# A change to a kernel

A Trainium2 kernel in raw Bass. Each change is traced through the code before it is run; then its result is given, and at the end why.

## The inputs

From the reference program:

~~~python
D_MODEL = 1024
BATCH = 1
SEQ = 1024
DEPTH = 1
DEC_BATCH = 8
DEC_SEQ = 8
PAST_LEN = 2048
PAGE_SIZE = 128
ATTN_HEADS = 8
HEAD_DIM = 64
ATTN_WIDTH = ATTN_HEADS * HEAD_DIM
N_KV_HEADS = 2
KV_GROUP = ATTN_HEADS // N_KV_HEADS
IDX_HEADS = 8
IDX_DIM = 64
INDEX_TOPK = 256
ROPE_THETA = 500000.0
Q_BLOCK = 128
CONV_CH = D_MODEL - ATTN_WIDTH
CONV_WIDTH = 31
D_FF = 4 * D_MODEL
RMS_EPS = 1e-6
LN_EPS = 1e-5
IN_SIZES = (ATTN_WIDTH, N_KV_HEADS * HEAD_DIM, N_KV_HEADS * HEAD_DIM,
            IDX_HEADS * IDX_DIM, IDX_DIM, IDX_HEADS, CONV_CH, CONV_CH)
D_IN = sum(IN_SIZES)
kernel_name = 'hymba_conformer_dsa_decoder_step'
_drawn_inputs = setup_inputs
def setup_inputs(seed: int = 0) -> dict:
    key = jax.random.key(seed)
    ks = jax.random.split(key, 24)
    n_pages = PAST_LEN // PAGE_SIZE
    n_used = DEC_BATCH * n_pages
    n_pool = n_used + n_used // 4
    nrm = jax.random.normal
    f32 = jnp.float32
    page_table = jax.random.permutation(ks[0], n_pool)[:n_used].reshape(DEC_BATCH, n_pages).astype(jnp.int32)
    return {
        'x_prompt': nrm(ks[1], (BATCH, SEQ, D_MODEL), f32),
        'x_sample': nrm(ks[2], (DEC_BATCH, DEC_SEQ, D_MODEL), f32),
        'cache_k': nrm(ks[3], (DEPTH, n_pool, PAGE_SIZE, N_KV_HEADS, HEAD_DIM), f32),
        'cache_v': nrm(ks[4], (DEPTH, n_pool, PAGE_SIZE, N_KV_HEADS, HEAD_DIM), f32),
        'cache_idx_k': nrm(ks[5], (DEPTH, n_pool, PAGE_SIZE, IDX_DIM), f32),
        'state_conv': 0.5 * nrm(ks[6], (DEPTH, DEC_BATCH, CONV_WIDTH - 1, CONV_CH), f32),
        'page_table': page_table,
        'norm_mix_pre': 1.0 + 0.05 * nrm(ks[7], (DEPTH, D_MODEL), f32),
        'w_in': nrm(ks[8], (DEPTH, D_MODEL, D_IN), f32) * D_MODEL ** -0.5,
        'conv_dw_w': nrm(ks[9], (DEPTH, CONV_WIDTH, CONV_CH), f32) * CONV_WIDTH ** -0.5,
        'conv_dw_b': 0.02 * nrm(ks[10], (DEPTH, CONV_CH), f32),
        'conv_ln_g': 1.0 + 0.05 * nrm(ks[11], (DEPTH, CONV_CH), f32),
        'conv_ln_b': 0.02 * nrm(ks[12], (DEPTH, CONV_CH), f32),
        'w_out': nrm(ks[13], (DEPTH, ATTN_WIDTH + CONV_CH, D_MODEL), f32) * (ATTN_WIDTH + CONV_CH) ** -0.5,
        'norm_mix_post': 1.0 + 0.05 * nrm(ks[14], (DEPTH, D_MODEL), f32),
        'norm_mlp_pre': 1.0 + 0.05 * nrm(ks[15], (DEPTH, D_MODEL), f32),
        'w_up': nrm(ks[16], (DEPTH, D_MODEL, D_FF), f32) * D_MODEL ** -0.5,
        'w_down': nrm(ks[17], (DEPTH, D_FF, D_MODEL), f32) * D_FF ** -0.5,
        'norm_mlp_post': 1.0 + 0.05 * nrm(ks[18], (DEPTH, D_MODEL), f32),
    }
def setup_inputs(seed=0):
    import zlib
    import numpy as np
    out = dict(_drawn_inputs(seed))
    spreads = {}
    factors = {'conv_ln_b': 3.777}
    for name, (base, spread) in spreads.items():
        noise = np.random.default_rng([zlib.crc32(name.encode()), seed]).standard_normal(out[name].shape)
        drawn = base * np.exp(spread * noise) if base else spread * noise
        out[name] = __import__('jax').numpy.asarray(drawn.astype(out[name].dtype))
    for name, factor in factors.items():
        out[name] = (out[name] * factor).astype(out[name].dtype)
    return out
~~~

## The kernel

This version passes the check below. Parts that the changes do not touch are left out, as marked.

~~~python
from contextlib import ExitStack
import numpy as np
import concourse.bass as bass
from concourse import mybir
F32 = mybir.dt.float32
BF16 = mybir.dt.bfloat16
U32 = mybir.dt.uint32
I32 = mybir.dt.int32
ALU = mybir.AluOpType
ACT = mybir.ActivationFunctionType
AX_X = mybir.AxisListType.X
P = 128
D = 1024
KC = D // P
SEQ = 1024
NB = 8
NT = 8
T = SEQ + NB * NT
RT = SEQ // P + 1
PAST = 2048
PAGE = 128
NPG = PAST // PAGE
RUN = PAST // P
KEYS = PAST + NT
HD = 64
NH = 8
NKV = 2
GRP = NH // NKV
TOPK = 256
CCH = 512
CC = CCH // P
CW = 31
HIST = CW - 1
# ... lines 34 to 38 left out
BIG = 2.0 ** 100
LOW = -3.0e38
SCALE = HD ** -0.5
GRP_COLS = (512, HD + 2 * P + NH, 512)
GRP_OFF = (0, 512, 512 + GRP_COLS[1])
# ... lines 44 to 51 left out
SEL_BLOCKS = [i for i in range(SEQ // P) if P * (i + 1) > TOPK]
# ... lines 53 to 58 left out
MK_OFF = [P * (i * (i + 1) // 2) for i in range(SEQ // P)]
# ... lines 60 to 62 left out
PH = 8
CG = P // PH
NCG = CC * PH
XP = (HIST + 2 + SEQ) // PH
XS = (HIST + 2 + NT) // PH
XT = XP + NB * XS
XRUN = XT - XS + 1
XO = T // PH
STEPS = 5
CONV_BANK = 3
NSET = len(SEL_BLOCKS) + 1
def build(nc, a, out):
    with ExitStack() as whole:
        ps = whole.enter_context(nc.psum_tensor("ps", [P, 8, 512], F32))
        bank = [ps[:, i, :] for i in range(8)]
        def sb_in(stack, name, shape, dt=F32):
            return stack.enter_context(nc.sbuf_tensor(name, shape, dt))
        def sem(name):
# ... lines 81 to 87 stand in the diff
        m["page_rep"] = sb_in(whole, "page_rep", [P, 2 * NB], I32)
        m["neghalf"] = sb_in(whole, "neghalf", [P, 1])
        with ExitStack() as qkv:
# ... lines 91 to 98 left out
            m["up"] = sb_in(qkv, "up", [P, NCG, XT])
            m["kT"] = sb_in(qkv, "kT", [P, T])
            m["v"] = sb_in(qkv, "v", [P, RT, P])
# ... lines 102 to 111 stand in the diff
                    phase_select(nc, s2, sem, sb_in, ps, bank, m, a, out)
            with ExitStack() as st:
                phase_attend(nc, st, sem, sb_in, ps, bank, m, a, out)
# ... lines 115 to 121 stand in the diff
    wi = sb_in(st, "wi", [P, RT, NH])
    XB = 3
# ... lines 124 to 135 left out
    bqi = sb_in(st, "bqi", [P, NPAIR, 2, NH, NT])
    wsel = sb_in(st, "wsel", [P, NPAIR, NB * NT])
    wtmp = sb_in(st, "wtmp", [P, NPAIR, NH])
# ... lines 139 to 145 stand in the diff
    scores = m["moT"][:, 0:CC, :].rearrange("p c t -> p (c t)")
    scoresS = m["scoresS"]
    room = m["moT"][:, CC:KC, :].rearrange("p c t -> p (c t)")
# ... lines 149 to 153 left out
    s_w = [sem(f"p_w{i}") for i in range(2)]
    s_sq = sem("p_sq")
    s_ms = sem("p_ms")
# ... lines 157 to 159 left out
    s_te = sem("p_te")
    s_z = sem("p_z")
    s_ze = sem("p_ze")
# ... lines 163 to 174 left out
    s_ke = sem("p_ke")
# ... lines 176 to 195 left out
    for kind, n in plan:
# ... lines 197 to 207 left out
    with nc.Block() as block:
        @block.sync
        def _(sp):
            w3 = a["w_rows"].rearrange("(k p) n -> p k n", p=P)
            sp.dma_start(x[:, 0, :], a["x"][0:P, :]).then_inc(s_x[0], 16)
            sp.dma_start(neghalf[:], a["neghalf"]).then_inc(s_first, 16)
            sp.dma_start(identf[:], a["identf"]).then_inc(s_first, 16)
# ... lines 215 to 225 stand in the diff
                sp.dma_start(x[0:n, i % XB, :], a["x"][i * P:i * P + n, :]).then_inc(s_x[i % XB], 16)
            for i in range(RT):
# ... lines 228 to 236 left out
        def _(pool):
# ... lines 238 to 271 left out
            def rotate(u):
                g, i = units[u]
                n, h = rows_of(i), ROT_HEADS[g]
                zz = z[0:n, u % 2, 0:h * HD].rearrange("p (h d) -> p h d", d=HD)
                x1, x2 = zz[:, :, 0:HALF], zz[:, :, HALF:ROT]
                cos = cs[0:n, 0, i, :].unsqueeze(1).broadcast_to([n, h, HALF])
                sin = cs[0:n, 1, i, :].unsqueeze(1).broadcast_to([n, h, HALF])
                t = [rt[0:n, u % 2, k, 0:h * HALF].rearrange("p (h d) -> p h d", d=HALF) for k in range(4)]
                pool.wait_ge(s_ze, u + 1)
                nc.gpsimd.tensor_tensor(t[0], x1, cos, ALU.mult).then_inc(s_ro, 1)
                nc.gpsimd.tensor_tensor(t[1], x2, sin, ALU.mult).then_inc(s_ro, 1)
                nc.gpsimd.tensor_tensor(t[2], x2, cos, ALU.mult).then_inc(s_ro, 1)
                nc.gpsimd.tensor_tensor(t[3], x1, sin, ALU.mult).then_inc(s_ro, 1)
                pool.wait_ge(s_ro, 5 * u + 4)
                nc.gpsimd.tensor_tensor(x1, t[0], t[1], ALU.subtract).then_inc(s_ro, 1)
                pool.wait_ge(s_ro, 5 * u + 5)
                nc.gpsimd.tensor_tensor(x2, t[2], t[3], ALU.add).then_inc(s_rot, 1)
# ... lines 289 to 301 left out
        def _(act):
# ... lines 303 to 309 left out
            def normalise(i):
                n = rows_of(i)
                act.wait_ge(s_rs, i + 1)
                nc.scalar.activation(x[0:n, i % XB, :], x[0:n, i % XB, :], ACT.Copy,
                                     scale=rstd[0:n, i:i + 1]).then_inc(s_xn, 1)
            def take_z(u):
                g, i = units[u]
                n = rows_of(i)
                act.wait_ge(s_z, u + 1)
# ... lines 319 to 322 left out
                src = bank[2 + u % 2]
                if g == 1:
                    nc.scalar.copy(m["v"][0:n, i, :], src[0:n, V0:V0 + P])
                    nc.scalar.copy(wi[0:n, i, :], src[0:n, W0:W0 + NH])
                nc.scalar.copy(z[0:n, u % 2, 0:GRP_COLS[g]], src[0:n, 0:GRP_COLS[g]]).then_inc(s_ze, 1)
# ... lines 328 to 334 stand in the diff
                    if n + 1 < RT:
# ... lines 336 to 356 left out
        def _(pe):
# ... lines 358 to 372 left out
            def project(u):
                g, i = units[u]
                n, w = rows_of(i), GRP_COLS[g]
                pe.wait_ge(s_w[g], 16)
                pe.wait_ge(s_te, turned[("x", i, 1)] + 1)
                if u >= 2:
# ... lines 379 to 385 stand in the diff
                n, e = rows_of(i), turned[("t", u)]
# ... lines 387 to 395 left out
            pe.wait_ge(s_te, W_EVENT)
# ... lines 397 to 422 left out
            pe.wait_ge(s_set, 2 + NPAIR)
            def head_sums(q):
# ... lines 425 to 430 left out
                last = nc.tensor.matmul(bank[c % 2][0:NB * NT, 0:n], wsel[:, pr, :], halves[:, q % 4, 0:n],
                                        start=(pr == 0), stop=(pr == NPAIR - 1))
                last.then_inc(s_sw, 1)
# ... lines 434 to 440 stand in the diff
                    head_sums(q - 1)
            head_sums(len(ssteps) - 1)
        @block.vector
        def _(dve):
            nc.vector.memset(kiL[HD:P, :].bitcast(F32), 0.0).then_inc(s_pad, 1)
            dve.wait_ge(s_first, 16 * 3)
            def take_x(i, half):
# ... lines 448 to 450 left out
                src = bank[e % 2].rearrange("p (c t) -> p c t", c=4)[:, :, 0:n]
# ... lines 452 to 483 left out
                    last = nc.vector.tensor_copy(m["kT"][:, cols], src[:, 1, :])
# ... lines 485 to 506 left out
            for k, (i, h) in enumerate(steps):
# ... lines 508 to 513 left out
                else:
                    dve.wait_ge(s_acc, k)
                    nc.vector.scalar_tensor_tensor(out=o, in0=relus[:, k % 2, 0:n], scalar=w, in1=o,
                                                   op0=ALU.mult, op1=ALU.add).then_inc(s_acc, 1)
# ... lines 518 to 522 left out
            for c, (s, n) in enumerate(key_chunks(KEYS)):
                dve.wait_ge(s_sw, NPAIR * (c + 1))
                if s < PAST:
                    nc.vector.tensor_copy(scoresS[:, s:s + n], bank[c % 2][0:NB * NT, 0:n]).then_inc(s_se, 1)
                else:
# ... lines 528 to 541 stand in the diff
    gate = stage[:, 0:768].rearrange("p (b t) -> p b t", b=2)
# ... lines 543 to 561 left out
    part = sb_in(st, "part", [P, 3, NSET], U32)
    count = sb_in(st, "count", [P, NSET])
# ... lines 564 to 573 stand in the diff
    s_c = sem("s_c")
    s_w = [sem(f"s_w{i}") for i in range(3)]
    s_h = sem("s_h")
    s_ho = sem("s_ho")
    s_dw = sem("s_dw")
    s_zero = sem("s_zero")
    s_eye = sem("s_eye")
    s_in = [sem(f"s_in{i}") for i in range(2)]
# ... lines 582 to 587 stand in the diff
    s_acnt = sem("s_acnt")
# ... lines 589 to 592 left out
    s_t = sem("s_t")
    s_tadd = sem("s_tadd")
    s_tr = sem("s_tr")
    s_te = sem("s_te")
    s_tq = sem("s_tq")
    s_tqe = sem("s_tqe")
    s_z = sem("s_z")
    s_ze = sem("s_ze")
    s_ro = sem("s_ro")
    s_rot = sem("s_rot")
    s_u = sem("s_u")
# ... lines 604 to 621 stand in the diff
        behind.setdefault(int((q + 1) * SIDE_PACE) + 1, []).append(q)
    q_behind = {int(len(uunits) * SIDE_PACE + 1.4 * (i + 1)) + 1: i for i in range(3)}
    HIST_BIT = 4
    NCB = -(-NCG // CONV_BANK)
    conv_groups = lambda k: range(CONV_BANK * k, min(CONV_BANK * (k + 1), NCG))
    HEV = 2
    with nc.Block() as block:
        @block.sync
# ... lines 630 to 640 stand in the diff
            sp.wait_ge(s_zero, 3)
            for s in range(PH):
                y0 = PH + 1 - s
                for q in range(PH):
                    sp.dma_start(dwp[s * CG:(s + 1) * CG, q * CC:(q + 1) * CC, y0:y0 + CW],
                                 a["dw"][q * CG:(q + 1) * CG, :, :]).then_inc(s_dw, 16)
            st_rows = a["state_conv"].rearrange("(b r) c -> b r c", b=NB)
            sp.dma_start(out["conv_s"][:, 0:HIST - NT, :], st_rows[:, NT:HIST, :]).then_inc(s_ho, 16)
            sp.wait_ge(s_um, len(uunits))
            sp.wait_ge(s_un, 1)
            sp.wait_ge(s_te, HEV)
            for q in range(PH):
                for s in range(PH):
                    rows, groups = slice(s * CG, (s + 1) * CG), slice(q * CC, (q + 1) * CC)
# ... lines 655 to 670 left out
            for i in range(2):
                sp.wait_ge(s_co[i], 16 * 4 * PH)
        @block.gpsimd
        def _(pool):
            nc.gpsimd.memset(usm[:], 0.0).then_inc(s_zero, 1)
# ... lines 676 to 682 stand in the diff
                pool.wait_ge(s_g, q + 1)
                wp = min(w, SEQ - t0)
# ... lines 685 to 693 left out
            pool.wait_ge(s_um, len(uunits))
# ... lines 695 to 699 left out
            def diagonal(g):
                if g >= 3:
                    pool.wait_ge(s_cg, g - 2)
                nc.gpsimd.tensor_tensor(wdiag[:, g % 3, :].rearrange("p (y c) -> p y c", c=CG),
# ... lines 704 to 714 stand in the diff
                cos = cs[0:n, 0, i, :].unsqueeze(1).broadcast_to([n, NH, HALF])
                sin = cs[0:n, 1, i, :].unsqueeze(1).broadcast_to([n, NH, HALF])
                t = [rt[0:n, i % 2, k, :].rearrange("p (h d) -> p h d", d=HALF) for k in range(4)]
                pool.wait_ge(s_ze, i + 1)
                if i >= 2:
                    pool.wait_ge(s_rot, i - 1)
                nc.gpsimd.tensor_tensor(t[0], x1, cos, ALU.mult).then_inc(s_ro, 1)
                nc.gpsimd.tensor_tensor(t[1], x2, sin, ALU.mult).then_inc(s_ro, 1)
                nc.gpsimd.tensor_tensor(t[2], x2, cos, ALU.mult).then_inc(s_ro, 1)
                nc.gpsimd.tensor_tensor(t[3], x1, sin, ALU.mult).then_inc(s_ro, 1)
                pool.wait_ge(s_ro, 5 * i + 4)
# ... lines 726 to 733 stand in the diff
                act.wait_ge(s_tr, e + 1)
                act.wait_ge(s_zero, 1)
                hb = NB // HEV
                src = bank[e].rearrange("p (c r) -> p c r", c=CC)[:, :, 0:hb * HIST].rearrange("p c (b r) -> p c b r", b=hb)
                dst = usm[:, :, :, e * hb * XS:(e + 1) * hb * XS].rearrange("p c s (b x) -> p c b x s", x=XS)
# ... lines 739 to 742 left out
                last.then_inc(s_te, 1)
            def take_turn(i):
                n = rows_of(i)
                act.wait_ge(s_tq, i + 1)
                nc.scalar.activation(m["qT"][:, :, i * P:i * P + n],
                                     bank[i % 2].rearrange("p (c t) -> p c t", c=4)[:, :, 0:n], ACT.Copy,
                                     scale=SCALE).then_inc(s_tqe, 1)
            def take_q(i):
                n = rows_of(i)
# ... lines 752 to 758 stand in the diff
                wp = min(w, SEQ - t0)
# ... lines 760 to 764 left out
                nc.scalar.copy(ua[:, q % 2, 0:w], bank[b0][:, 0:w]).then_inc(s_g, 1)
# ... lines 766 to 772 stand in the diff
            for it in range(BITS):
                act.wait_ge(s_cand, it + 1)
                for j in ACT_SETS:
                    n, sc, mk = sets[j]
                    last = nc.scalar.activation(mk, sc, ACT.Sign, bias=cand[0:n, j:j + 1].bitcast(F32),
                                                accum_out=count[0:n, j:j + 1])
# ... lines 779 to 786 left out
            act.wait_ge(s_tr, HEV + 1)
            nc.scalar.copy(tail[0:HIST, 0, :], bank[0][0:HIST, :]).then_inc(s_te, 1)
            act.wait_ge(s_tr, HEV + 2)
            nc.scalar.copy(tail[0:SROWS, 1, :], bank[1][0:SROWS, :]).then_inc(s_te, 1)
            for it in sorted(behind):
# ... lines 792 to 811 stand in the diff
                pe.wait_ge(s_h, 16)
                for e in range(HEV):
# ... lines 814 to 818 left out
            def turn_q(i):
                n = rows_of(i)
                pe.wait_ge(s_rot, i + 1)
                if i >= 2:
                    pe.wait_ge(s_tqe, i - 1)
                for c in range(GRP):
                    last = nc.tensor.transpose(bank[i % 2][:, c * P:c * P + n], z[0:n, i % 3, c * P:(c + 1) * P],
                                               identf[0:n, 0:n])
                last.then_inc(s_tq, 1)
            for q, (n, c) in enumerate(uunits):
                t0, w = TCH[n]
                pe.wait_ge(s_w[c // 2], 16)
                if q >= 3:
                    pe.wait_ge(s_g, q - 2)
# ... lines 833 to 839 stand in the diff
                    turn_history()
            def turn_new_rows():
                pe.wait_ge(s_um, len(uunits))
                pe.wait_ge(s_te, HEV)
                for c in range(CC):
                    last = nc.tensor.transpose(bank[0][0:HIST, c * P:(c + 1) * P], ulast[:, c, :], identf[:])
                last.then_inc(s_tr, 1)
# ... lines 847 to 887 stand in the diff
            for i in range(SEQ // P):
# ... lines 889 to 944 left out
            dve.wait_ge(s_cnt, counted[0])
# ... lines 946 to 951 left out
            thr = v[:].bitcast(F32)
            count_all(range(NSET), v, ALU.is_gt)
            dve.wait_ge(s_cnt, counted[0])
# ... lines 955 to 968 stand in the diff
                                             ALU.max).then_inc(s_t, 1)
                dve.wait_ge(s_t, 3 * q + 3)
# ... lines 971 to 990 stand in the diff
    kpT = sb_in(st, "kpT", [P, 2, PAST])
# ... lines 992 to 998 left out
    lnv = sb_in(st, "lnv", [P, 2, RT])
# ... lines 1000 to 1007 stand in the diff
    vpage = [vpage0, vpage1]
    prob = kpT[:].rearrange("p s n -> p (s n)")[:, 0:3 * SEQ].rearrange("p (s n) -> p s n", s=3)
# ... lines 1010 to 1018 left out
    s_z = sem("a_z")
# ... lines 1020 to 1023 left out
    s_m = sem("a_m")
    s_p = sem("a_p")
    s_t = sem("a_t")
    s_e = sem("a_e")
# ... lines 1028 to 1036 stand in the diff
    s_ke = sem("a_ke")
    s_ss = sem("a_ss")
# ... lines 1039 to 1054 left out
    s_dg = sem("a_dg")
# ... lines 1056 to 1060 left out
    NHD = len(heads)
    WIDE = 10
    turns, first_turn, wide_turn = [], [], []
# ... lines 1064 to 1070 left out
    head_turns = [[e for e, t in enumerate(turns) if t[0] == j and t[2]] for j in range(NHD)]
# ... lines 1072 to 1074 left out
    with nc.Block() as block:
        @block.sync
        def _(sp):
# ... lines 1078 to 1081 left out
        def _(pool):
            def load(cache, dst, b, s):
                pool.indirect_dma_start(out=dst, out_offset=None,
# ... lines 1085 to 1093 stand in the diff
            for b in range(4):
                load(a["cache_v"], vpage[b // 2][:, b % 2, :], b, s_vp[b // 2])
# ... lines 1096 to 1121 left out
        def _(act):
            def take_turn(e):
                j, b0, nb = turns[e]
                act.wait_ge(s_t, e + 1)
                if j >= 4:
                    act.wait_ge(s_o, j // 2 - 1)
                nc.scalar.copy(probT[:, j // 2 % 2, j % 2, b0:b0 + nb, :],
                               bank[4 + e % 2].rearrange("p (b t) -> p b t", t=P)[:, 0:nb, :]).then_inc(s_e, 1)
            def take_wide(r):
                act.wait_ge(s_t, wide_turn[r] + 1)
                if r >= 1:
                    act.wait_ge(s_am, r)
                nc.scalar.copy(rwide[:], bank[4 + wide_turn[r] % 2]).then_inc(s_e, 1)
            def query_high(r):
                i = heads[r * NH][0]
                if r >= 2:
                    act.wait_ge(s_s, NH * (r - 1))
                for kv in range(NKV):
# ... lines 1140 to 1161 stand in the diff
                if 1 <= j <= NHD:
                    for e in head_turns[j - 1]:
# ... lines 1164 to 1214 left out
        def _(pe):
            def scores(j):
                i, g, kv = heads[j]
# ... lines 1218 to 1229 stand in the diff
                pe.wait_ge(s_p, j + 1)
                for e in head_turns[j]:
                    _, b0, nb = turns[e]
# ... lines 1233 to 1237 left out
                    last.then_inc(s_t, 1)
            def values(pair):
                i, g, _ = heads[2 * pair]
# ... lines 1241 to 1250 left out
            def widen(r):
                e = wide_turn[r]
# ... lines 1253 to 1266 stand in the diff
                if 1 <= j <= NHD:
# ... lines 1268 to 1361 left out
            for k in range(NPAIR):
# ... lines 1363 to 1373 left out
                nc.tensor.transpose(bank[7][:, P:2 * P], aoS[:, k % 2, :], identf[:]).then_inc(s_sa, 1)
# ... lines 1375 to 1379 left out
        @block.vector
# ... lines 1381 to 1387 stand in the diff
                dve.wait_ge(s_o, GRP * (r + 1))
                nc.vector.tensor_tensor(moT[:, 0:GRP, i * P:(i + 1) * P],
                                        bank[6 + r % 2].rearrange("p (g t) -> p g t", t=P),
                                        rwide[:].rearrange("p (g t) -> p g t", t=P), ALU.mult).then_inc(s_am, 1)
            def query_low(r):
                i = heads[r * NH][0]
                for kv in range(NKV):
                    rows, low = slice(kv * HD, (kv + 1) * HD), slice((1 - kv) * HD, (2 - kv) * HD)
# ... lines 1396 to 1408 stand in the diff
                    n = P * (i + 1)
# ... lines 1410 to 1418 stand in the diff
                        c = j - NH
                        nc.vector.tensor_scalar(conv[:, c, :], conv[:, c, :], gvec[:, 2 * KC + c:2 * KC + c + 1], None,
                                                ALU.add).then_inc(s_cb, 1)
# ... lines 1422 to 1425 left out
            dve.wait_ge(s_z, 1)
            for kv in range(NKV):
                rows = slice(kv * HD, (kv + 1) * HD)
# ... lines 1429 to 1511 left out
def phase_out_mlp(nc, st, sem, sb_in, ps, bank, m, a, out):
    identf, moT, gvec, neghalf = m["identf"], m["moT"], m["gvec"], m["neghalf"]
# ... lines 1514 to 1516 left out
    NTC = len(TCH)
# ... lines 1518 to 1538 left out
    s_g = sem("o_g")
# ... lines 1540 to 1556 left out
    s_t = sem("o_t")
# ... lines 1558 to 1575 left out
    UPS, DNS = FG * NTC, KC * NTC
    UPG = 2 * FG
    NBK = 6
# ... lines 1579 to 1899 left out
    for pr in range(NB // 2):
# ... lines 1901 to 1972 left out
~~~

## The check

Each version is built for the chip and then run in the instruction-level simulator with its race detector on. The run must end, and the outputs must be finite and agree with the reference within bounds. A version can fail by a data race, a semaphore race, a deadlock, NaN or inf, wrong values, a read of memory that it has not written, or a refusal by the build. The simulator fills memory that was never written with NaN and refuses most reads of bytes that still belong to an earlier tile.

## Change 1, to the kernel above

~~~diff
--- before.py
+++ after.py
@@ -81,7 +81,6 @@
             return whole.enter_context(nc.semaphore(name))
         m = {}
         m["identf"] = sb_in(whole, "identf", [P, P])
-        m["identb"] = sb_in(whole, "identb", [P, P], BF16)
         m["moT"] = sb_in(whole, "moT", [P, KC, T])
         m["gvec"] = sb_in(whole, "gvec", [P, 2 * KC + CC * 3])
         m["page_row"] = sb_in(whole, "page_row", [P, NB], I32)
@@ -102,10 +101,16 @@
             m["maskS"] = sb_in(qkv, "maskS", [NB * NT, KEYS], BF16)
             m["rep"] = sb_in(qkv, "rep", [NB * NT, NB // 2, P])
             m["repb"] = sb_in(qkv, "repb", [NB * NT, NB // 2, P], BF16)
+            with ExitStack() as weights:
+                w0 = sb_in(weights, "w0", [P, KC, 512])
+            m["keys"] = sb_in(qkv, "keys", [P, 2 * NKV * SEQ], F32R)
+            m["kH"], m["kL"] = [m["keys"][:, i * NKV * SEQ:(i + 1) * NKV * SEQ].rearrange("p (k t) -> p k t", k=NKV)
+                                for i in range(2)]
             with ExitStack() as st:
                 m["hT"] = sb_in(st, "hT", [P, KC, T])
                 m["scoresS"] = sb_in(st, "scoresS", [NB * NT, KEYS])
-                m["wring"] = sb_in(st, "wring", [P, 2, KC, 512])
+                w1 = sb_in(st, "w1", [P, KC, 512])
+                m["w"] = [w0[:], w1[:]]
                 with ExitStack() as s2:
                     phase_project(nc, s2, sem, sb_in, ps, bank, m, a, out)
                 with ExitStack() as s2:
@@ -115,7 +120,7 @@
         with ExitStack() as st:
             phase_out_mlp(nc, st, sem, sb_in, ps, bank, m, a, out)
 def phase_project(nc, st, sem, sb_in, ps, bank, m, a, out):
-    identf, hT, wring, gvec, neghalf = m["identf"], m["hT"], m["wring"], m["gvec"], m["neghalf"]
+    identf, hT, wslot, gvec, neghalf = m["identf"], m["hT"], m["w"], m["gvec"], m["neghalf"]
     NPAIR = NB // 2
     qi2 = [m["qi_even"], m["qi_odd"]]
     kiH, kiL = m["kiH"], m["kiL"]
@@ -139,7 +144,7 @@
     wat = sb_in(st, "wat", [P, NPAIR])
     kiN = sb_in(st, "kiN", [P, NPAIR, NT])
     page_row = m["page_row"]
-    kiS = wring[:].rearrange("p s k n -> p (s k n)").rearrange("p (r n) -> p r n", r=NPAIR)
+    kiS = [wslot[pr // 2].rearrange("p k n -> p (k n)")[:, pr % 2 * PAST:(pr % 2 + 1) * PAST] for pr in range(NPAIR)]
     square = relus[:, 0, 0:D]
     halves = relus[:].rearrange("p a (h n) -> p (a h) n", h=2)
     wide = [ps[:, 4 + 2 * q:6 + 2 * q, :].rearrange("p b n -> p (b n)") for q in range(2)]
@@ -215,11 +220,11 @@
             sp.dma_start(gvec[:], a["gvec"]).then_inc(s_first, 16)
             for i in range(1, XB):
                 sp.dma_start(x[:, i, :], a["x"][i * P:(i + 1) * P, :]).then_inc(s_x[i], 16)
-            sp.dma_start(wring[:, 0, :, :], w3[:, :, 0:GRP_OFF[1]]).then_inc(s_w[0], 16)
+            sp.dma_start(wslot[0], w3[:, :, 0:GRP_OFF[1]]).then_inc(s_w[0], 16)
             for name, dst in (("cs", cs), ("lim", lim), ("limS", limS), ("rep", m["rep"]), ("repT", repT),
                               ("hsel", hsel)):
                 sp.dma_start(dst[:], a[name]).then_inc(s_const, 16)
-            sp.dma_start(wring[:, 1, :, 0:GRP_COLS[1]], w3[:, :, GRP_OFF[1]:GRP_OFF[2]]).then_inc(s_w[1], 16)
+            sp.dma_start(wslot[1][:, :, 0:GRP_COLS[1]], w3[:, :, GRP_OFF[1]:GRP_OFF[2]]).then_inc(s_w[1], 16)
             for i in range(XB, RT):
                 sp.wait_ge(s_tr, turned[("x", i - XB, 1)] + 1)
                 n = rows_of(i)
@@ -328,7 +333,7 @@
             def take_pages(e):
                 act.wait_ge(s_kt, e + 1)
                 pr, q = e // (NPG // 4), e % (NPG // 4)
-                nc.scalar.copy(kiS[:, pr, q * 512:(q + 1) * 512], bank[2 + e % 2]).then_inc(s_ke, 1)
+                nc.scalar.copy(kiS[pr][:, q * 512:(q + 1) * 512], bank[2 + e % 2]).then_inc(s_ke, 1)
             sum_squares(0)
             for kind, n in plan:
                 if kind == "x":
@@ -379,7 +384,7 @@
                     pe.wait_ge(s_ze, u - 1)
                 for k in range(KC):
                     last = nc.tensor.matmul(bank[2 + u % 2][0:n, 0:w], hT[:, k, i * P:i * P + n],
-                                            wring[:, g % 2, k, 0:w], start=(k == 0), stop=(k == KC - 1))
+                                            wslot[g % 2][:, k, 0:w], start=(k == 0), stop=(k == KC - 1))
                 last.then_inc(s_z, 1)
             def turn_z(u):
                 g, i = units[u]
@@ -434,7 +439,7 @@
             for q, (c, s, n, pr) in enumerate(ssteps):
                 k = len(steps) + q
                 pe.wait_ge(s_r, k - 3 if q >= 4 else len(steps))
-                keys = kiS[:, pr, s:s + n] if s < PAST else kiN[:, pr, :]
+                keys = kiS[pr][:, s:s + n] if s < PAST else kiN[:, pr, :]
                 nc.tensor.matmul(bank[4 + q % 4][:, 0:n], bqi[:, pr, :, :, :].rearrange("p a h t -> p (a h t)"),
                                  keys, start=True, stop=True).then_inc(s_s, 1)
                 if q >= 1:
@@ -528,14 +533,15 @@
                     nc.vector.tensor_tensor(scoresS[:, s:s + n], bank[c % 2][0:NB * NT, 0:n], limS[:],
                                             ALU.min).then_inc(s_se, 1)
 def phase_select(nc, st, sem, sb_in, ps, bank, m, a, out):
-    identf, hT, wring, gvec = m["identf"], m["hT"], m["wring"], m["gvec"]
+    identf, hT, wslot, gvec = m["identf"], m["hT"], m["w"], m["gvec"]
+    kT, kH, kL = m["kT"], m["kH"], m["kL"]
     moT, mask, maskS, scoresS = m["moT"], m["mask"], m["maskS"], m["scoresS"]
     up = m["up"]
     scores = moT[:, 0:CC, :].rearrange("p c t -> p (c t)")
     conv = moT[:, CC:KC, :]
     upr = conv.rearrange("p c t -> p (c t)")[:, 0:CC * PH * XP].rearrange("p (c s x) -> p c s x", c=CC, s=PH)
     usm = sb_in(st, "usm", [P, CC, PH, NB * XS])
-    wq = wring[:, 0, :, :]
+    wq = wslot[0]
     SROWS = NB * NT
     QC = GRP_COLS[2]
     stage = sb_in(st, "stage", [P, 3 * STEPS * P])
@@ -564,10 +570,10 @@
     keep = sb_in(st, "keep", [P, NSET], U32)
     keepf = sb_in(st, "keepf", [P, NSET])
     need = sb_in(st, "need", [P, NSET])
-    used = wring[:, 0, :, :].rearrange("p k n -> p (k n)")
+    used = wslot[1].rearrange("p k n -> p (k n)")
     order = used[:, 0:KEYS]
-    tie = [wring[:, 1, :, :].rearrange("p k n -> p (k n)")[:, b * KEYS:b * KEYS + KEYS // 2].bitcast(BF16)
-           for b in range(2)]
+    tie = [used[:, KEYS:KEYS + KEYS // 2].bitcast(BF16),
+           usm[:].rearrange("p c s x -> p (c s x)")[:, 0:KEYS // 2].bitcast(BF16)]
     sets = [(P, scores[:, SC_OFF[i]:SC_OFF[i] + P * (i + 1)], mask[:, MK_OFF[i]:MK_OFF[i] + P * (i + 1)])
             for i in SEL_BLOCKS] + [(SROWS, scoresS[:], maskS[:])]
     dve_sets = [j for j in range(NSET) if j not in ACT_SETS]
@@ -582,6 +588,8 @@
     s_dg = sem("s_dg")
     s_cg = sem("s_cg")
     s_ce = sem("s_ce")
+    s_ms = sem("s_ms")
+    s_kh = sem("s_kh")
     s_co = [sem(f"s_co{i}") for i in range(2)]
     s_init = sem("s_init")
     s_cnt = sem("s_cnt")
@@ -604,18 +612,29 @@
     s_g = sem("s_g")
     s_um = sem("s_um")
     s_un = sem("s_un")
+    EVENTS = [("q", 0), ("q", 1), ("q", 2), ("c", 0), ("q", 3), ("c", 1), ("q", 4), ("c", 2), ("c", 3), ("q", 5),
+              ("c", 4), ("c", 5), ("q", 6), ("c", 6), ("q", 7), ("c", 7), ("q", 8), ("c", 8), ("c", 9), ("c", 10)]
+    turn_after = {}
+    for e, (kind, i) in enumerate(EVENTS):
+        if kind == "q":
+            turn_after.setdefault(min(max(e + 2, 4), len(EVENTS) - 1), []).append(i)
     TIE_ORDER = [NSET - 1] + list(reversed(range(NSET - 1)))
-    def tie_parts(j):
+    def tie_sources(j):
         n, sc, mk = sets[j]
         if j < NSET - 1:
-            return [(slice(0, sc.shape[1]), mk, sc)]
-        past = lambda x: x[:, 0:PAST].rearrange("n (r p) -> n p r", r=RUN)
-        return [(slice(0, PAST), past(mk), past(sc)), (slice(PAST, KEYS), mk[:, PAST:], sc[:, PAST:])]
-    def shaped(j, x, s):
+            return [(slice(0, sc.shape[1]), sc)]
+        return [(slice(0, PAST), sc[:, 0:PAST].rearrange("n (r p) -> n p r", r=RUN)), (slice(PAST, KEYS), sc[:, PAST:])]
+    def tie_targets(j):
+        n, sc, mk = sets[j]
+        if j < NSET - 1:
+            return [(slice(0, sc.shape[1]), mk)]
+        return [(slice(0, PAST), mk[:, 0:PAST].rearrange("n (r p) -> n r p", r=RUN)), (slice(PAST, KEYS), mk[:, PAST:])]
+    def shaped(j, x, s, view):
         x = x[0:sets[j][0], s]
-        return x.rearrange("n (p r) -> n p r", r=RUN) if j == NSET - 1 and s.start == 0 else x
+        return x.rearrange(view, r=RUN) if j == NSET - 1 and s.start == 0 else x
     CONSTS = 6
     BITS = 31
+    COUNTS = BITS + 3
     uunits = [(n, c) for c in range(CC) for n in range(len(TCH))]
     behind = {}
     for q in range(len(uunits)):
@@ -630,11 +649,11 @@
         def _(sp):
             wr = a["w_rows"].rearrange("(k p) n -> p k n", p=P)
             wu = a["w_u"].rearrange("(k p) n -> p k n", p=P)
-            sp.dma_start(wring[:, 0, :, :], wu[:, :, 0:512]).then_inc(s_w[0], 16)
+            sp.dma_start(wslot[0], wu[:, :, 0:512]).then_inc(s_w[0], 16)
             for name, dst in (("bits", bits), ("allones", allones), ("start", start), ("goal", goal),
                               ("causal", causal), ("cs", cs)):
                 sp.dma_start(dst[:], a[name]).then_inc(s_c, 16)
-            sp.dma_start(wring[:, 1, :, :], wu[:, :, 512:1024]).then_inc(s_w[1], 16)
+            sp.dma_start(wslot[1], wu[:, :, 512:1024]).then_inc(s_w[1], 16)
             sp.dma_start(hist[:], a["state_conv"].rearrange("(s r) c -> r s c", s=2)).then_inc(s_h, 16)
             sp.wait_ge(s_u, len(uunits) // 2)
             sp.dma_start(wq, wr[:, :, GRP_OFF[2]:]).then_inc(s_w[2], 16)
@@ -676,7 +695,6 @@
             nc.gpsimd.memset(upr[:, :, :, 0:(HIST + 2) // PH], 0.0).then_inc(s_zero, 1)
             nc.gpsimd.memset(dwp[:], 0.0).then_inc(s_zero, 1)
             nc.gpsimd.tensor_copy(m["repb"][:], m["rep"][:])
-            nc.gpsimd.tensor_copy(m["identb"][:], identf[:])
             pool.wait_ge(s_c, 16 * CONSTS)
             for q, (n, c) in enumerate(uunits):
                 t0, w = TCH[n]
@@ -704,11 +722,7 @@
                                         eye[:].unsqueeze(1).broadcast_to([P, STEPS * PH, CG]),
                                         dwp[:, g, :].unsqueeze(2).broadcast_to([P, STEPS * PH, CG]),
                                         ALU.mult).then_inc(s_dg, 1)
-            pool.wait_ge(s_eye, 1)
-            pool.wait_ge(s_dw, 16 * PH * PH)
-            for g in range(3):
-                diagonal(g)
-            for i in range(RT):
+            def rotate(i):
                 n = rows_of(i)
                 zz = z[0:n, i % 3, :].rearrange("p (h d) -> p h d", d=HD)
                 x1, x2 = zz[:, :, 0:HALF], zz[:, :, HALF:ROT]
@@ -726,8 +740,20 @@
                 nc.gpsimd.tensor_tensor(x1, t[0], t[1], ALU.subtract).then_inc(s_ro, 1)
                 pool.wait_ge(s_ro, 5 * i + 5)
                 nc.gpsimd.tensor_tensor(x2, t[2], t[3], ALU.add).then_inc(s_rot, 1)
-            for g in range(3, NCG):
+            pool.wait_ge(s_eye, 1)
+            pool.wait_ge(s_dw, 16 * PH * PH)
+            for g in conv_groups(0):
                 diagonal(g)
+            for kind, i in EVENTS:
+                if kind == "q":
+                    rotate(i)
+                elif i >= 1:
+                    for g in conv_groups(i):
+                        diagonal(g)
+            pool.wait_ge(s_dg, NCG)
+            pool.wait_ge(s_z, RT)
+            for kv in range(NKV):
+                nc.gpsimd.memset(kL[(1 - kv) * HD:(2 - kv) * HD, kv, :].bitcast(F32), 0.0)
         @block.scalar
         def _(act):
             def take_history(e):
@@ -752,7 +778,7 @@
                 act.wait_ge(s_z, i + 1)
                 if i >= 3:
                     act.wait_ge(s_tq, i - 2)
-                nc.scalar.copy(z[0:n, i % 3, :], bank[2 + i % 6][0:n, 0:QC]).then_inc(s_ze, 1)
+                nc.scalar.copy(z[0:n, i % 3, :], bank[2 + EVENTS.index(("q", i)) % 6][0:n, 0:QC]).then_inc(s_ze, 1)
             def take_u(q):
                 n, c = uunits[q]
                 t0, w = TCH[n]
@@ -766,7 +792,7 @@
             def take_conv(k):
                 g0, ng = conv_groups(k).start, len(conv_groups(k))
                 act.wait_ge(s_cg, g0 + ng)
-                src = bank[2 + (RT + k) % 6][:, 0:CONV_BANK * XRUN].rearrange("p (g x) -> p g x", x=XRUN)[:, 0:ng, :]
+                src = bank[2 + EVENTS.index(("c", k)) % 6][:, 0:CONV_BANK * XRUN].rearrange("p (g x) -> p g x", x=XRUN)[:, 0:ng, :]
                 nc.scalar.copy(up[:, g0:g0 + ng, 0:SEQ // PH], src[:, :, 0:SEQ // PH])
                 late = src[:, :, SEQ // PH:].rearrange("p g (b x) -> p g b x", x=XS)[:, :, :, XS - 1]
                 nc.scalar.copy(up[:, g0:g0 + ng, SEQ // PH:XO], late).then_inc(s_ce, 1)
@@ -792,20 +818,25 @@
                 if it >= BITS:
                     for q in behind[it]:
                         take_u(q)
+            def scale_masks():
+                act.wait_ge(s_cnt, COUNTS)
+                for j in TIE_ORDER:
+                    mk = sets[j][2]
+                    nc.scalar.activation(mk, mk, ACT.Copy, scale=BIG, bias=-BIG).then_inc(s_ms, 1)
             taken = [i for it, i in q_behind.items() if it < BITS]
-            for i in range(RT + 3):
-                if i < RT and i not in taken:
+            for e, (kind, i) in enumerate(EVENTS):
+                if kind == "c":
+                    take_conv(i)
+                elif i not in taken:
                     take_q(i)
-                if i >= 3:
-                    take_turn(i - 3)
-            for k in range(NCB - 3):
-                take_conv(k)
-            for q, j in enumerate(TIE_ORDER):
-                act.wait_ge(s_tadd, q + 1)
-                mk = sets[j][2]
-                nc.scalar.activation(mk, mk, ACT.Copy, scale=BIG, bias=-BIG)
-            for k in range(NCB - 3, NCB):
-                take_conv(k)
+                for q in turn_after.get(e, ()):
+                    take_turn(q)
+                if e == 4:
+                    scale_masks()
+            act.wait_ge(s_z, RT)
+            for kv in range(NKV):
+                for half in (kv, 1 - kv):
+                    nc.scalar.copy(kH[half * HD:(half + 1) * HD, kv, :], kT[kv * HD:(kv + 1) * HD, 0:SEQ]).then_inc(s_kh, 1)
         @block.tensor
         def _(pe):
             def turn_history():
@@ -833,7 +864,7 @@
                 for half in range(2):
                     col = (c % 2) * 2 * P + half * P
                     for k in range(KC):
-                        last = nc.tensor.matmul(bank[2 + 2 * (q % 3) + half][:, 0:w], wring[:, c // 2, k, col:col + P],
+                        last = nc.tensor.matmul(bank[2 + 2 * (q % 3) + half][:, 0:w], wslot[c // 2][:, k, col:col + P],
                                                 hT[:, k, t0:t0 + w], start=(k == 0), stop=(k == KC - 1))
                 last.then_inc(s_u, 1)
                 if q == 1:
@@ -847,41 +878,41 @@
                 for c in range(CC):
                     last = nc.tensor.transpose(bank[1][0:SROWS, c * P:(c + 1) * P], unew[:, c, :], identf[:])
                 last.then_inc(s_tr, 1)
-            pe.wait_ge(s_w[2], 16)
-            for i in range(RT):
+            def bank_free(e):
+                if e < 6:
+                    pe.wait_ge(s_g, len(uunits) - 2 + e // 2)
+                else:
+                    kind, i = EVENTS[e - 6]
+                    pe.wait_ge(s_ze if kind == "q" else s_ce, i + 1)
+            def project_q(e, i):
                 n = rows_of(i)
-                if i >= 6:
-                    pe.wait_ge(s_ze, i - 5)
-                else:
-                    pe.wait_ge(s_g, len(uunits) - 2 + i // 2)
+                bank_free(e)
                 for k in range(KC):
-                    last = nc.tensor.matmul(bank[2 + i % 6][0:n, 0:QC], hT[:, k, i * P:i * P + n], wq[:, k, :],
+                    last = nc.tensor.matmul(bank[2 + e % 6][0:n, 0:QC], hT[:, k, i * P:i * P + n], wq[:, k, :],
                                             start=(k == 0), stop=(k == KC - 1))
                 last.then_inc(s_z, 1)
-                if i == 5:
-                    turn_new_rows()
-                    pe.wait_ge(s_te, HEV + 2)
-                    turn_q(0)
-                    turn_q(1)
-                if i >= 5:
-                    turn_q(i - 3)
-            def conv_bank(k):
-                if k < 6:
-                    pe.wait_ge(s_ze, RT + k - 5)
-                else:
-                    pe.wait_ge(s_ce, k - 5)
+            def convolve(e, k):
+                bank_free(e)
                 for g in conv_groups(k):
                     pe.wait_ge(s_in[g // CC // 4], 16 * 8 * PH)
                     pe.wait_ge(s_dg, g + 1)
-                    o = bank[2 + (RT + k) % 6][:, (g % CONV_BANK) * XRUN:(g % CONV_BANK + 1) * XRUN]
+                    o = bank[2 + e % 6][:, (g % CONV_BANK) * XRUN:(g % CONV_BANK + 1) * XRUN]
                     for j in range(STEPS):
                         last = nc.tensor.matmul(o, wdiag[:, g % 3, j * P:(j + 1) * P], up[:, g, j:j + XRUN],
                                                 start=(j == 0), stop=(j == STEPS - 1))
                     last.then_inc(s_cg, 1)
-            for k in range(NCB):
-                conv_bank(k)
-                if k < 3:
-                    turn_q(RT - 3 + k)
+            pe.wait_ge(s_w[2], 16)
+            for e, (kind, i) in enumerate(EVENTS):
+                if kind == "q":
+                    project_q(e, i)
+                else:
+                    convolve(e, i)
+                if e == 3:
+                    turn_new_rows()
+                if e == 4:
+                    pe.wait_ge(s_te, HEV + 2)
+                for q in turn_after.get(e, ()):
+                    turn_q(q)
         @block.vector
         def _(dve):
             dve.wait_ge(s_c, 16 * CONSTS)
@@ -955,14 +986,16 @@
             nc.vector.tensor_scalar(need[:], count[:], -1.0, float(TOPK), ALU.mult, ALU.add).then_inc(s_t, 1)
             dve.wait_ge(s_t, 1)
             dve.wait_ge(s_u, len(uunits))
-            dve.wait_ge(s_z, RT)
+            for i in range(2):
+                dve.wait_ge(s_in[i], 16 * 8 * PH)
             for q, j in enumerate(TIE_ORDER):
                 n, sc, mk = sets[j]
                 w = sc.shape[1]
                 if q >= 2:
                     dve.wait_ge(s_tadd, q - 1)
-                for s, _, src in tie_parts(j):
-                    last = nc.vector.tensor_scalar(shaped(j, tie[q % 2], s), src, thr[0:n, j:j + 1], None, ALU.is_equal)
+                for s, src in tie_sources(j):
+                    last = nc.vector.tensor_scalar(shaped(j, tie[q % 2], s, "n (p r) -> n p r"), src, thr[0:n, j:j + 1],
+                                                   None, ALU.is_equal)
                 last.then_inc(s_t, 1)
                 dve.wait_ge(s_t, 3 * q + 2)
                 nc.vector.tensor_tensor_scan(order[0:n, 0:w], tie[q % 2][0:n, 0:w], tie[q % 2][0:n, 0:w], 0.0, ALU.add,
@@ -971,20 +1004,27 @@
                 nc.vector.scalar_tensor_tensor(out=tie[q % 2][0:n, 0:w], in0=order[0:n, 0:w], scalar=need[0:n, j:j + 1],
                                                in1=tie[q % 2][0:n, 0:w], op0=ALU.is_le, op1=ALU.mult).then_inc(s_t, 1)
                 dve.wait_ge(s_t, 3 * q + 4)
-                for s, dst, _ in tie_parts(j):
-                    last = nc.vector.tensor_tensor(dst, dst, shaped(j, tie[q % 2], s), ALU.add)
+                dve.wait_ge(s_ms, q + 1)
+                for s, dst in tie_targets(j):
+                    last = nc.vector.scalar_tensor_tensor(out=dst, in0=shaped(j, tie[q % 2], s, "n (p r) -> n r p"),
+                                                          scalar=BIG, in1=dst, op0=ALU.mult, op1=ALU.add)
                 last.then_inc(s_tadd, 1)
+            for kv in range(NKV):
+                rows = slice(kv * HD, (kv + 1) * HD)
+                dve.wait_ge(s_kh, 2 * kv + 1)
+                nc.vector.tensor_tensor(kL[rows, kv, :], kT[rows, 0:SEQ], kH[rows, kv, :], ALU.subtract)
 def phase_attend(nc, st, sem, sb_in, ps, bank, m, a, out):
     gvec, neghalf = m["gvec"], m["neghalf"]
     conv = m["moT"][:, CC:KC, :]
-    identf, identb, moT, mask, maskS = m["identf"], m["identb"], m["moT"], m["mask"], m["maskS"]
+    identf, moT, mask, maskS = m["identf"], m["moT"], m["mask"], m["maskS"]
+    kH, kL = m["kH"], m["kL"]
     qT, kT, v, repb = m["qT"], m["kT"], m["v"], m["repb"]
     NPAIR = NB // 2
     NBLK = SEQ // P
     F32R = mybir.dt.float32r
     mx = sb_in(st, "mx", [P, 4])
     rsum = sb_in(st, "rsum", [P, 2, NH])
-    rinv = sb_in(st, "rinv", [P, 2, NH])
+    rinv = sb_in(st, "rinv", [P, NH * HD])
     page_row = m["page_row"]
     kpage = sb_in(st, "kpage", [P, 2, RUN * P])
     vpage0 = sb_in(st, "vpage0", [P, 2, RUN * P])
@@ -1000,8 +1040,6 @@
     rwide = sb_in(st, "rwide", [P, GRP * P])
     with ExitStack() as prompt:
         qS = sb_in(prompt, "qS", [P, 2, NKV, GRP, P], F32R)
-        kH = sb_in(prompt, "kH", [P, NKV, SEQ], F32R)
-        kL = sb_in(prompt, "kL", [P, NKV, SEQ], F32R)
     with ExitStack() as sample:
         sq = sb_in(sample, "sq", [P, CC, 384])
     vpage1 = m["up"][:].rearrange("p g x -> p (g x)")[:, 0:2 * RUN * P].rearrange("p (b n) -> p b n", b=2)
@@ -1028,9 +1066,6 @@
     s_o = sem("a_o")
     s_ri = sem("a_ri")
     s_am = sem("a_am")
-    s_kh = sem("a_kh")
-    s_kz = sem("a_kz")
-    s_kl = sem("a_kl")
     s_qh = sem("a_qh")
     s_ql = sem("a_ql")
     s_kt = sem("a_kt")
@@ -1085,9 +1120,6 @@
                                         in_=cache.rearrange("a (q r) c -> (a q) (r c)", r=RUN),
                                         in_offset=bass.IndirectOffsetOnAxis(ap=page_row[:, b:b + 1], axis=0)
                                         ).then_inc(s, 16)
-            for kv in range(NKV):
-                nc.gpsimd.memset(kL[(1 - kv) * HD:(2 - kv) * HD, kv, :].bitcast(F32), 0.0).then_inc(s_kz, 1)
-            pool.wait_ge(s_kz, NKV)
             nc.gpsimd.memset(bq[:], 0.0).then_inc(s_z, 1)
             for b in range(2):
                 load(a["cache_k"], kpage[:, b, :], b, s_kp[b])
@@ -1140,22 +1172,16 @@
                     rows = slice(kv * HD, (kv + 1) * HD)
                     nc.scalar.copy(qS[rows, r % 2, kv, :, :], qT[rows, :, i * P:(i + 1) * P]).then_inc(s_qh, 1)
             query_high(0)
-            for kv in range(NKV):
-                for half in (kv, 1 - kv):
-                    nc.scalar.copy(kH[half * HD:(half + 1) * HD, kv, :], kT[kv * HD:(kv + 1) * HD, 0:SEQ]).then_inc(s_kh, 1)
             for j in range(NHD + 3):
                 if j < NHD:
                     i, g, kv = heads[j]
                     n = P * (i + 1)
                     act.wait_ge(s_m, j + 1)
-                    if j >= 3:
-                        act.wait_ge(s_t, head_turns[j - 3][-1] + 1)
                     r = j // NH
                     if j % NH == 0 and r >= 2:
                         act.wait_ge(s_ri, r - 1)
-                    nc.scalar.activation(prob[:, j % 3, 0:n],
-                                         ps[:, 2 * (j % 2):2 * (j % 2) + 2, :].rearrange("p b n -> p (b n)")[:, 0:n],
-                                         ACT.Exp, bias=mx[:, j % 4:j % 4 + 1],
+                    nc.scalar.activation(prob[:, j % 3, 0:n], prob[:, j % 3, 0:n], ACT.Exp, scale=-1.0,
+                                         bias=mx[:, j % 4:j % 4 + 1],
                                          accum_out=rsum[:, r % 2, g * NKV + kv:g * NKV + kv + 1]).then_inc(s_p, 1)
                     if j % NH == 2 and r + 1 < NBLK:
                         query_high(r + 1)
@@ -1218,12 +1244,11 @@
                 if j % NH == 0:
                     pe.wait_ge(s_ql, 2 * (j // NH + 1))
                 if j >= 2:
-                    pe.wait_ge(s_p, j - 1)
+                    pe.wait_ge(s_m, j - 1)
                 q = qS[:, j // NH % 2, kv, g, :]
                 for c, (s, n) in enumerate(key_chunks(P * (i + 1))):
                     o = bank[2 * (j % 2) + c][:, 0:n]
-                    nc.tensor.matmul(o, identb[:], mask[:, MK_OFF[i] + s:MK_OFF[i] + s + n], start=True, stop=False)
-                    nc.tensor.matmul(o, q, kH[:, kv, s:s + n], start=False, stop=False)
+                    nc.tensor.matmul(o, q, kH[:, kv, s:s + n], start=True, stop=False)
                     last = nc.tensor.matmul(o, q, kL[:, kv, s:s + n], start=False, stop=True)
                 last.then_inc(s_s, 1)
             def turn(j):
@@ -1253,14 +1278,9 @@
                 pe.wait_ge(s_ri, r + 1)
                 pe.wait_ge(s_e, e - 1)
                 for g in range(GRP):
-                    for kv in range(NKV):
-                        h = g * NKV + kv
-                        last = nc.tensor.matmul(bank[4 + e % 2][kv * HD:(kv + 1) * HD, g * P:(g + 1) * P],
-                                                rinv[:, r % 2, h:h + 1].broadcast_to([P, HD]), identf[:],
-                                                start=True, stop=True)
+                    last = nc.tensor.transpose(bank[4 + e % 2][:, g * P:(g + 1) * P], rinv[:, g * P:(g + 1) * P],
+                                               identf[:])
                 last.then_inc(s_t, 1)
-            pe.wait_ge(s_kh, 2 * NKV)
-            pe.wait_ge(s_kl, NKV)
             for j in range(NHD + 3):
                 if j < NHD:
                     scores(j)
@@ -1381,7 +1401,10 @@
         def _(dve):
             def invert(r):
                 dve.wait_ge(s_p, NH * (r + 1))
-                nc.vector.reciprocal(rinv[:, r % 2, :], rsum[:, r % 2, :]).then_inc(s_ri, 1)
+                if r >= 1:
+                    dve.wait_ge(s_t, wide_turn[r - 1] + 1)
+                nc.vector.reciprocal(rinv[:].rearrange("p (h d) -> p h d", d=HD),
+                                     rsum[:, r % 2, :].unsqueeze(2).broadcast_to([P, NH, HD])).then_inc(s_ri, 1)
             def place(r):
                 i = heads[r * NH][0]
                 dve.wait_ge(s_e, wide_turn[r] + 1)
@@ -1396,13 +1419,7 @@
                     dve.wait_ge(s_qh, NKV * r + kv + 1)
                     nc.vector.tensor_tensor(qS[low, r % 2, kv, :, :], qT[rows, :, i * P:(i + 1) * P],
                                             qS[rows, r % 2, kv, :, :], ALU.subtract).then_inc(s_ql, 1)
-            dve.wait_ge(s_kz, NKV)
             query_low(0)
-            for kv in range(NKV):
-                rows = slice(kv * HD, (kv + 1) * HD)
-                dve.wait_ge(s_kh, 2 * kv + 1)
-                nc.vector.tensor_tensor(kL[rows, kv, :], kT[rows, 0:SEQ], kH[rows, kv, :],
-                                        ALU.subtract).then_inc(s_kl, 1)
             for j in range(NHD + 6):
                 if j < NHD:
                     i, g, kv = heads[j]
@@ -1410,9 +1427,13 @@
                     dve.wait_ge(s_s, j + 1)
                     if j >= 4:
                         dve.wait_ge(s_p, j - 3)
-                    nc.vector.tensor_reduce(mx[:, j % 4:j % 4 + 1],
-                                            ps[:, 2 * (j % 2):2 * (j % 2) + 2, :].rearrange("p b n -> p (b n)")[:, 0:n],
-                                            AX_X, ALU.max, negate=True).then_inc(s_m, 1)
+                    if j >= 3:
+                        dve.wait_ge(s_t, head_turns[j - 3][-1] + 1)
+                    nc.vector.tensor_tensor_reduce(
+                        out=prob[:, j % 3, 0:n],
+                        in0=ps[:, 2 * (j % 2):2 * (j % 2) + 2, :].rearrange("p b n -> p (b n)")[:, 0:n],
+                        in1=mask[:, MK_OFF[i]:MK_OFF[i] + n], scale=-1.0, scalar=-LOW, op0=ALU.add, op1=ALU.min,
+                        accum_out=mx[:, j % 4:j % 4 + 1]).then_inc(s_m, 1)
                     if j % NH == 3 and j // NH + 1 < NBLK:
                         query_low(j // NH + 1)
                     if NH <= j < NH + CC:
~~~

### Trace

1. The hunks, in order:
 - `identb` goes.
 - `w0` is allocated and released, then `keys` (float32r, 16 KiB) is allocated; `w1` joins `hT`, and `wring` becomes `wslot`.
 - Project: `kiS` becomes a list of four views; DMA, copy and matmul operands follow.
 - Select: `used`/`order` move to slot 1, `tie[1]` moves into `usm`, and `s_ms`, `s_kh`, `EVENTS`, `turn_after` and `COUNTS` are added. Pool, Act and PE follow `EVENTS`. Act scales masks before the tie adds. `kH`/`kL` are built here.
 - Attend: `rinv` widens to 512 columns. The mask add moves from PE to a DVE `tensor_tensor_reduce` into `prob`; Exp runs in place. The `s_kh`/`s_kz`/`s_kl` waits go, and `widen` uses transposes.

2. Does `keys` overwrite live weights? `w0` has 8·512·4 = 16384 bytes and `keys` has 4096·4 = 16384, so they can coincide. Slot 0 is last read by `project_q`. Act's `kH` copies follow `act.wait_ge(s_z, RT)`, and Pool's `kL` memset follows `pool.wait_ge(s_z, RT)`. DVE writes `kL` after `s_kh >= 2*kv+1`, hence after that same point. For kv=0 DVE writes partitions 0–63 and the memset writes 64–127; kv=1 swaps them. The weight use closes at `s_z = 9`.

3. Are all key bytes written before attend reads them? `kH` gets both halves for both kv, and `kL` gets data plus zero rows. The removed PE waits concerned work now in the earlier Block. `repb` already crosses the same Block boundary without an increment.

4. `kiS[pr]`: slot `pr//2`, offset 0 or 2048, width 2048, ending at 4096. This matches a slot's 4096 columns.

5. Tie buffers. `order` takes 0:2056 of slot 1, `tie[0]` takes 2056:3084 of 4096. `tie[1]` needs 1028 words; `usm` has 4·8·8·5 = 1280. Slot 1 is last read by the u units, covered by `s_u`. Could DMA still read `usm`? DVE waits for both `s_in` at 16·64 = 1024, the totals `convolve` uses. Those DMAs follow `s_um`, `s_un` and `s_te`, so history, gated rows and saved new rows precede them. The dropped DVE wait on `s_z` protected slot 0, which `order` no longer uses.

6. Event order. NCG = 32 and NCB = 11; the list holds q0–q8 and c0–c10, twenty entries. `turn_after` gives 4:{0,1,2}, 6:{3}, 8:{4}, 11:{5}, 14:{6}, 16:{7}, 18:{8}. Banks are 2+e%6 on both PE and Act. For e=0..5 `bank_free` asks `s_g` 10,10,11,11,12,12, freeing pairs 2/3, 4/5, 6/7. At e=9 it asks `s_ce >= 1` (c0), at e=10 `s_ze >= 4` (q3), at e=19 `s_ce >= 7` (event 13, c6). Each matches the event that used that bank.

7. Is there a cycle at e=3..5? PE runs c0 from diagonals 0–2, which Pool makes first, and then `turn_new_rows`. Act takes both tails before its event loop, so `s_te = HEV+2` is reachable. PE projects q3 and turns q0, q1; Act's `take_q(3)` needs `s_tq >= 1`, then `take_turn(0)` releases `turn_q(2)`. Pool's `rotate(3)` gets `s_ze = 4`, then diagonals 3–5 need `s_cg` 1..3, already reached. At e=14 `take_q(7)` needs `s_tq >= 5`; turn 4 came after e=8. At e=16 `take_q(8)` needs 6; turn 5 came after e=11. The last conv uses diagonals 30, 31, waiting for `s_cg` 28, 29. No cycle appears.

8. `scale_masks` waits `s_cnt >= 34`. The increments and the number of counts are left out, so whether the final total equals `BITS + 3` is not decided by printed lines. DVE's search does not wait for later Act events in any printed line.

9. Mask arithmetic: is_gt gives 1 or 0, and scaling gives 0 or −2^100. DVE waits `s_ms >= q+1`, then adds tie·2^100, so a kept tie becomes 0. Both values fit bf16. For the sample set the source view writes ties in p·16+r order, and the target view reads them as (r,p) onto `mk` in (r,p). The eight-column remainder takes no rearrangement. Tie slot reuse waits `s_tadd >= q-1`; `order` reuse follows `3*q+4`.

10. Attend arithmetic: `prob = -(score + mask)`, and the min accumulator starting at 3e38 gives −max. Exp with scale −1 and bias −max gives exp(score + mask − max), with masked entries 0. DVE reads one PSUM input and one SBUF mask, and the Trainium skill's "PSUM — Partial Sum Buffer" allows one PSUM tensor input. The output is fp32 SBUF; `kpT` defaults to F32. The builder's argument semantics are read from the names.

11. Reuse there. DVE writes `prob[j%3]` after the last turn of head j−3; mx[j%4] waits `s_p >= j-3`. PE reuses the score pair after `s_m >= j-1`, meaning head j−2 was reduced, and Act no longer reads those banks. The zero region is still opened by the first matmul's `start=True`. Can DVE's turn wait deadlock? At j=8 it needs turn(5), issued in PE iteration 6 after exp(5), with scores(6) needing only `s_m >= 5`. Bank evacuations for it belong to Act iterations at or before 6, or a preceding wide turn. DVE has already issued the maxima these need.

12. `rinv`: DVE waits for `wide_turn[r-1]` before overwriting the single buffer. Column (2g+kv)·64+d transposes to partition kv·64+d in block g, as before. `sq` overlaid `qS` earlier too: 6144 bytes inside 8192.

13. Space. In project, keys plus `w1` equal `wring`. Attend gains 16 KiB of `keys`, loses 16 KiB of local kH/kL and gains about 1.9 KiB less 0.25 KiB. The total cannot be formed.

14. No printed fault remains. The riskiest new access is `kH`/`kL` over the live `w0`, closed by `act.wait_ge(s_z, RT)` and its Pool twin. Residual doubt sits on the unseen `s_cnt` total and the new reduce instruction. The forecast is a pass.

Verdict before the run: it passes the check (chance of passing: 77 in 100).

### Result

The version passed the check. It also gave the right result on a Trainium2 chip.

## Why change 1 passed

A near version failed with a data race:

~~~text
RaceCondition: Serialization hazard (Pool instruction with Q7 core 4 writing SBUF partitions 64-79 then Pool instruction with Q7 core 0 writing SBUF partitions 64-79): the earlier instruction is Pool instruction #249 and engine Pool is only synchronized with Pool instructions through #246 when the current instruction issues; two Q7 cores both reading, or both writing, the same 16 SBUF partitions at the same time can corrupt data and hang the Pool engine (seen on trn2 hardware). Make the Pool engine wait for the earlier instruction's completion before it issues the current one.
Earlier instruction:
[cut]
~~~

From that version to this one:

~~~diff
--- before.py
+++ after.py
@@ -751,4 +751,5 @@
                     for g in conv_groups(i):
                         diagonal(g)
+            pool.wait_ge(s_dg, NCG)
             pool.wait_ge(s_z, RT)
             for kv in range(NKV):
~~~

The easiest place to break is Pool's own queue at its end. `diagonal(31)` writes `wdiag` across 128 partitions from partition 0, so core 4 writes 64–79. The next write is `memset(kL[(1 - kv) * HD:(2 - kv) * HD, kv, :]...)` with kv = 0, starting at partition 64, so core 0 writes 64–79. The message states the rule: two Q7 cores both reading, or both writing, the same 16 partitions need the Pool engine to wait for the earlier completion. The GPSIMD page adds that consecutive Pool instructions are no barrier between cores.

`pool.wait_ge(s_dg, NCG)` supplies the wait, since all 32 diagonals increment `s_dg`. The near version lacks it. Its `pool.wait_ge(s_z, RT)` only shows that PE finished q8, event 16, and says nothing of the last diagonals. The newest knowledge came from `pool.wait_ge(s_cg, g - 2)` at g = 31, value 29, which proves diagonal 28. That fits the message: known through #246, unsynchronized #249, three later; likely diagonals 28 and 31.

The two memsets use disjoint partitions, 64–127 then 0–63. The weight bytes under `keys` are guarded separately by the `s_z` waits. The printed message names only this pair.

The trace in hindsight. The outcome was reached with the main risk unexamined. Step 2 settled `keys` over the weights through `s_z`, and step 14 ranked that as riskiest. Neither compared the Pool memset with the diagonals just before it, nor named `pool.wait_ge(s_dg, NCG)`.



Step 6 took twelve u units from a left-out `TCH`. Step 8 left the `s_cnt` total open, step 11 relied on the partly unprinted turn loop, and step 10 read the reduce's meaning from its argument names. The pass settles these for this build: 34 is reachable, no deadlock occurs, the reduce is accepted and correct, and the space suffices. The chip result agrees.

To carry over. When a Pool write starting at another partition is added behind Pool work over 128 partitions, check that a wait covers the last earlier Pool instruction's completion; a semaphore from another engine may prove only older ones.
